# A change to a kernel

A Trainium2 kernel in Tile for eight cores. Each change is traced through the code before it is run; then its result is given, and at the end why.

## The inputs

From the reference program:

~~~python
D_MODEL = 2048
BATCH = 1
SEQ = 256
DEPTH = 2
HEAD_DIM = 128
N_A = DEPTH // 2
N_B = DEPTH - N_A
N_HEADS_A = 12
N_KV_A = 2
HPG_A = N_HEADS_A // N_KV_A
CMP_LEN = 32
CMP_STRIDE = 16
CMP_HIDDEN = 256
SLC_BLK = 64
N_SEL = 16
WIN_A = 512
Q_BLK_A = 64
DIL_CONFIGS = ((128, 1), (512, 4), (2048, 16))
N_DIL_GROUPS = len(DIL_CONFIGS)
DIL_HEADS = 4
N_KV_B = DIL_HEADS
Q_BLK_B = 128
N_MEM = 256
N_MEM_HEADS = 4
D_FF = -(-(8 * D_MODEL) // (3 * 256)) * 256
ROPE_THETA = 10000.0
EPS = 1e-6
NEG_INF = -1e30
TINY = 1e-30
A_Q = N_HEADS_A * HEAD_DIM
A_KV = 6 * N_KV_A * HEAD_DIM
A_GATE = 3 * N_HEADS_A
MEM_Q = N_MEM_HEADS * HEAD_DIM
A_IN = A_Q + A_KV + A_GATE + MEM_Q
A_OUT_IN = A_Q + MEM_Q
B_Q = N_DIL_GROUPS * DIL_HEADS * HEAD_DIM
B_IN = B_Q + MEM_Q
B_OUT_IN = DIL_HEADS * HEAD_DIM + MEM_Q
kernel_name = "yoco_nsa_dilated_mem_swiglu"
~~~

The reference program's inputs, by name, type and shape, before any split over the cores:

~~~text
x: bfloat16 [1, 256, 2048]
mem: bfloat16 [1, 256, 2048]
a_norm_attn: bfloat16 [1, 2048]
a_w_in: bfloat16 [1, 2048, 3620]
a_gate_bias: bfloat16 [1, 36]
a_cmp_pe_k: bfloat16 [1, 32, 128]
a_cmp_w1_k: bfloat16 [1, 4096, 256]
a_cmp_w2_k: bfloat16 [1, 256, 128]
a_cmp_pe_v: bfloat16 [1, 32, 128]
a_cmp_w1_v: bfloat16 [1, 4096, 256]
a_cmp_w2_v: bfloat16 [1, 256, 128]
a_norm_mem: bfloat16 [1, 2048]
a_w_mem_kv: bfloat16 [1, 2048, 1024]
a_w_out: bfloat16 [1, 2048, 2048]
a_norm_ffn: bfloat16 [1, 2048]
a_w_gate: bfloat16 [1, 2048, 5632]
a_w_up: bfloat16 [1, 2048, 5632]
a_w_down: bfloat16 [1, 5632, 2048]
kv_norm: bfloat16 [2048]
w_kv_shared: bfloat16 [2048, 1024]
b_norm_attn: bfloat16 [1, 2048]
b_w_in: bfloat16 [1, 2048, 2048]
b_norm_mem: bfloat16 [1, 2048]
b_w_mem_kv: bfloat16 [1, 2048, 1024]
b_w_out: bfloat16 [1, 1024, 2048]
b_norm_ffn: bfloat16 [1, 2048]
b_w_gate: bfloat16 [1, 2048, 5632]
b_w_up: bfloat16 [1, 2048, 5632]
b_w_down: bfloat16 [1, 5632, 2048]
final_norm: bfloat16 [2048]
~~~

## The kernel

This version passes the check below. Parts that the changes do not touch are left out, as marked.

~~~python
import numpy as np
import ml_dtypes
import concourse.bass as bass
from concourse import mybir
S8 = ("core_a", "core_b", "hbm")
BF = mybir.dt.bfloat16
H = mybir.dt.float16
HS = 1.0 / 16
F32 = mybir.dt.float32
ACT = mybir.ActivationFunctionType
OP = mybir.AluOpType
X = mybir.AxisListType.X
G8 = [list(range(8))]
D = 2048
KT = 16
T = 128
# ... lines 17 to 44 left out
MA0, MA1, MC0, MC1, MB0, MB1, MEND = 0, 128, 384, 391, 406, 406 + 384, 406 + 384 + 768
def _consts():
# ... lines 47 to 50 left out
    masks = np.zeros((8, 128, MEND), np.float32)
    for c in range(8):
        for h in range(2):
# ... lines 54 to 58 left out
            masks[c, 0:96, (MA0, MA1)[h]:(MA0, MA1)[h] + n] = np.tile(causal, (6, 1))
            nb = (NB0, NB)[h]
            ends = np.arange(nb) * 16 + 31
            cm = np.where(ends[None, :] <= t[:, None], 0.0, NEG)
            masks[c, 0:96, (MC0, MC1)[h]:(MC0, MC1)[h] + nb] = np.tile(cm, (6, 1))
            dist = t[:, None] - keys[None, :]
            for g, (w, r) in enumerate(((128, 1), (512, 4), (2048, 16))):
                ok = (dist >= 0) & (dist <= w) & (dist % r == 0)
                m = np.where(ok, 0.0, NEG)
                off = (MB0, MB1)[h] + g * n
                for hh in range(4):
                    masks[c, 32 * hh:32 * hh + 16, off:off + n] = m
# ... lines 71 to 76 left out
    hm = np.zeros((96, 6), np.float32)
    for i in range(96):
        hm[i, i // 16] = 1.0
    bf = ml_dtypes.bfloat16
    return (np.ascontiguousarray(cs.reshape(128, 512)).astype(np.float32), masks.astype(bf), flags,
            hm, np.eye(128, dtype=np.float32).astype(bf))
def kernel(tc, ins, outs):
    nc = tc.nc
    out = outs[0]
    V, A, P, PE = nc.vector, nc.scalar, nc.gpsimd, nc.tensor
    cs_np, mk_np, fl_np, hm_np, id_np = _consts()
    cs_d = nc.inline_tensor(cs_np, name="c_cs")
    mk_d = nc.inline_tensor(mk_np, name="c_masks")
    fl_d = nc.inline_tensor(fl_np, name="c_flags")
    hm_d = nc.inline_tensor(hm_np, name="c_hm")
    id_d = nc.inline_tensor(id_np, name="c_id")
    sp = nc.sync.partition_id()
    vp = nc.vector.partition_id()
    with tc.sbuf_pool(name="sb", bufs=1) as sb, tc.sbuf_pool(name="wk", bufs=2) as wk, \
            tc.psum_pool(name="ps", bufs=1) as ps, tc.manual_schedule():
        SY = mybir.DependencyInfo(mybir.DependencyClass.Sync, mybir.DependencyReason.DATA)
        chain = []
        def ld(o, i):
# ... lines 100 to 106 stand in the diff
            chain.append(d)
            return d
        def bank(name, dt=F32):
            return ps.tile([128, 512 if dt == F32 else 1024], dt, name=name, tag="b", bufs=8)
        early2 = sb.tile([128, 2 * KT * FF], BF, name="early2", tag="wgu")
        xin = [early2[:, D * h:D * h + D] for h in range(2)]
        ident = sb.tile([128, 128], BF, name="ident")
        gsrc0 = sb.tile([16, 128], BF, name="gsrc0")
        gsrc = sb.tile([86, 128], BF, name="gsrc")
        cs = sb.tile([128, 2, 256], F32, name="cs")
        fl = sb.tile([128, 6], F32, name="fl")
        gnames = ("a_norm_attn", "a_norm_mem", "kv_norm", "b_norm_attn", "b_norm_mem", "a_norm_ffn", "b_norm_ffn", "final_norm")
        def ld_gain(i):
            n = gnames[i]
            v = ins[n] if n in ("kv_norm", "final_norm") else ins[n][0]
            o = 16 * i if i < 5 else 80 + 2 * (i - 5)
            ld(gsrc[o:o + (16 if i < 5 else 2), :], v.rearrange("(k p) -> k p", p=128))
        ld(xin[0], ins["x"][0, 0:128, :])
        lds(ident[:], id_d[:, :])
        lds(gsrc0[:], ins["a_norm_attn"][0].rearrange("(k p) -> k p", p=128))
        ld(xin[1], ins["x"][0, 128:256, :])
        win = ins["a_w_in"][0].rearrange("(k p) c -> p k c", p=128)
        wkt = sb.tile([128, KT, 128], BF, name="wkt")
        ok_ = sp * 128 + ((sp + 2) // 8) * 256 + 1536
        ld(wkt[:], win[:, :, bass.ds(ok_, 128)])
        wv = sb.tile([128, KT, 64], BF, name="wv")
        ov = sp * 64 + (sp // 4) * 256 + 2304
        ld(wv[:], win[:, :, bass.ds(ov, 64)])
        ld(fl[:], fl_d[bass.ds(sp, 1)].rearrange("a p f -> p (a f)"))
        ld(cs[:].rearrange("p a t -> p (a t)"), cs_d[:, :])
        wq = sb.tile([128, KT, 256], BF, name="wq")
        oq = sp * 256 + ((sp + 2) // 8) * 1572
        ld(wq[:], win[:, :, bass.ds(oq, 256)])
# ... lines 140 to 172 stand in the diff
            src = ins[f"{l}_w_out"][0].rearrange("(k p) c -> p k c", p=128)
            for k in range(0, kt, 4):
                ldw(t[:, k:k + 4], src[:, k:k + 4])
            return t
        def new_gu(l):
            t = sb.tile([128, 2 * KT * FF], BF, name=f"wgu{l}", tag="wgu")
            return t[:].rearrange("p (k c) -> p k c", k=KT)
        def load_gu(l, t, k0, k1):
            gs = ins[f"{l}_w_gate"][0].rearrange("(k p) c -> p k c", p=128)
            us = ins[f"{l}_w_up"][0].rearrange("(k p) c -> p k c", p=128)
            for k in range(k0, k1, 2):
                ldw(t[:, k:k + 2, 0:FF], gs[:, k:k + 2])
                ldw(t[:, k:k + 2, FF:2 * FF], us[:, k:k + 2])
        def load_dn(l):
            wdt = sb.tile([128, 6, D], BF, name=f"wdown{l}", tag="wdown")
            ds_ = ins[f"{l}_w_down"][0]
            for k in range(5):
                for j in range(2):
                    ldw(wdt[:, k, 1024 * j:1024 * j + 1024], ds_[128 * k:128 * k + 128, 1024 * j:1024 * j + 1024])
            ldw(wdt[0:64, 5, :], ds_[640:704, :])
# ... lines 193 to 198 left out
        load_gu("a", wgua, 4, KT)
        identh = sb.tile([128, 128], H, name="identh")
        V.tensor_copy(identh[:], ident[:])
# ... lines 202 to 210 left out
        for h in range(2):
            V.tensor_copy(exp6[:, h].rearrange("p (a b) -> p a b", a=6), ident[0:32, 16 * h:16 * h + 16].unsqueeze(1).to_broadcast([32, 6, 16]))
        ones8 = onesf[0:8, :]
        def warm(n):
            p = bank("warm")
            for _ in range(n):
                PE.matmul(p[:, 0:512], lhsT=ident[:], rhs=ident[:].unsqueeze(1).to_broadcast([128, 4, 128]), start=True, stop=True)
# ... lines 218 to 222 left out
        def g_at_rows():
            tp = bank("tpg", BF)
# ... lines 225 to 227 left out
        def gain_rows():
            tp = bank("tpg", BF)
            PE.transpose(tp[:, 0:86], gsrc[:], ident[0:86, 0:86])
            V.tensor_copy(gains[:], tp[:, 0:86])
        _, g_mem, g_kv, g_b, g_memb = (gains[:, 16 * i:16 * i + 16] for i in range(5))
        g_ffa, g_ffb, g_fin = (gains[:, 80 + 2 * i:82 + 2 * i] for i in range(3))
        def rope_base(i, h):
            t = wk.tile([128, 2, 128], F32, name="rt", tag="rt", bufs=4)
            tok = slice(128 * h, 128 * h + 128)
            P.tensor_scalar(out=t[:, 0], in0=cs[:, 0, tok], scalar1=fl[:, 2 * i:2 * i + 1], scalar2=fl[:, 2 * i + 1:2 * i + 2],
                            op0=OP.mult, op1=OP.add)
            P.tensor_scalar(out=t[:, 1], in0=cs[:, 1, tok], scalar1=fl[:, 2 * i:2 * i + 1], scalar2=None, op0=OP.mult)
            return t
        def rope_scale(t, rb):
            V.tensor_tensor(out=t[:], in0=t[:], in1=rb.unsqueeze(1).to_broadcast([128, 2, 128]), op=OP.mult)
        def bcast_col(col, dst):
            dgf = wk.tile([128, 128], F32, name="dgf", tag="rb", bufs=1)
            V.tensor_scalar(out=dgf[:], in0=ident[:], scalar1=col, scalar2=None, op0=OP.mult)
            p = bank("rbp")
            PE.matmul(p[:, 0:128], lhsT=onesf[:], rhs=dgf[:], start=True, stop=True)
# ... lines 248 to 254 stand in the diff
        def prep_x(h):
# ... lines 256 to 262 stand in the diff
                tpx = bank("tpx", BF).rearrange("p (k t) -> p k t", k=8)
                for k in range(8):
                    PE.transpose(tpx[:, k], xin[h][:, 128 * (8 * j + k):128 * (8 * j + k) + 128], ident[:])
                banks.append(tpx)
            if h == 0:
                g_at_rows()
# ... lines 269 to 275 stand in the diff
            for k in range(k0, k1):
                V.scalar_tensor_tensor(out=xlo[:, k, tok], in0=xb[h][0][k // 8][:, k % 8], scalar=g_at[:, k:k + 1], in1=xT[:, k, tok], op0=OP.mult, op1=OP.subtract)
        def prep_r1(h):
            ss = xb[h][1]
            rc_ = sb.tile([128, 1], F32, name=f"rxc{h}")
            V.tensor_scalar(out=ss[:, 1:2], in0=ss[:, 0:1], scalar1=1.0 / D, scalar2=EPS, op0=OP.mult, op1=OP.add)
            P.tensor_tensor(out=rc_[:], in0=ss[:, 1:2], in1=mhalf[:], op=OP.pow)
            rxc[h] = rc_
        def prep_r2(h):
            rb_ = wk.tile([128, 128], F32, name=f"rxb{h}", tag=f"r{h}", bufs=1)
# ... lines 286 to 289 left out
        def blend(pst, n, dst):
            tb = wk.tile([128, 256], H, name="blt", tag="blt", bufs=1)
            A.activation(out=tb[:, 0:n * 128], in_=pst, func=ACT.Copy)
            tq = bank("tpb", H)
            for i in range(n):
                PE.transpose(tq[:, 128 * i:128 * i + 128], tb[:, 128 * i:128 * i + 128], identh[:])
            V.tensor_scalar(out=dst, in0=tq[:, 0:n * 128], scalar1=fl[:, 5:6], scalar2=None, op0=OP.mult)
            V.scalar_tensor_tensor(out=dst, in0=tb[:, 0:n * 128], scalar=fl[:, 4:5], in1=dst, op0=OP.mult, op1=OP.add)
        def fold(t, g):
            for k in range(KT):
                A.activation(out=t[:, k].bitcast(H), in_=t[:, k], func=ACT.Copy, scale=g[:, k:k + 1])
                yield
        mshs = {}
        def mem_norm_a(h):
# ... lines 304 to 310 stand in the diff
        def mem_norm_b(h):
            sh = memin[h].bitcast(H)
            V.tensor_scalar(out=sh, in0=memin[h], scalar1=mshs[h][:, 1:2], scalar2=None, op0=OP.mult)
        def mem_norm_c(h):
            tok = slice(128 * h, 128 * h + 128)
            sh = memin[h].bitcast(H)
            for j in range(2):
# ... lines 318 to 328 stand in the diff
            b = wk.tile([128, 2, 128], F32, name="rb", tag="rb", bufs=1)
            p3 = pst.rearrange("p (i t) -> p i t", i=n)
            co, si = (tab[:, j].unsqueeze(1).to_broadcast([128, n, 128]) for j in range(2))
            V.tensor_tensor(out=b[0:64, 0:n], in0=p3[64:128], in1=si[64:128], op=OP.mult)
            V.tensor_tensor(out=b[64:128, 0:n], in0=p3[0:64], in1=si[0:64], op=OP.mult)
            V.tensor_tensor(out=a[:, 0:n], in0=p3, in1=co, op=OP.mult)
            return a, b
        def bcast(cc, sem, o, i, **kw):
            inc = cc.remote_dma_broadcast_einops(o, i, remote_sem=sem, **kw)
            cc.wait_inc(sem, inc, acquire=[o])
        class Stat:
            def __init__(self, ssall, name):
                self.ss, self.name = ssall, name
            def a(self):
                p = bank("str")
                PE.matmul(p[:, 0:1], lhsT=self.ss, rhs=ones8[:, 0:1], start=True, stop=True)
                rc = wk.tile([128, 2], F32, name="rcs", tag="rc")
                V.tensor_scalar(out=rc[:, 0:1], in0=p[:, 0:1], scalar1=HS * HS / D, scalar2=HS * HS * EPS, op0=OP.mult, op1=OP.add)
                P.tensor_tensor(out=rc[:, 1:2], in0=rc[:, 0:1], in1=mhalf[:], op=OP.pow)
                self.dgf = wk.tile([128, 128], F32, name="dgf", tag="rb", bufs=1)
                V.tensor_scalar(out=self.dgf[:], in0=ident[:], scalar1=rc[:, 1:2], scalar2=None, op0=OP.mult)
            def b(self):
                self.r = wk.tile([128, 128], F32, name=self.name, tag="r" + self.name[-1], bufs=1)
                p = bank("rbp")
# ... lines 353 to 356 left out
        def send_h(cc, sems, h, gain, dst, ssdst):
            hsrc = hT[h]
            hb = wk.tile([128, 2, T], H, name="hb", tag="hb", bufs=1)
            sqt = wk.tile([128, 2, T], BF, name="sqt", tag="sqt", bufs=1)
            if gain is None:
                V.tensor_scalar(out=hb[:], in0=hsrc[:], scalar1=HS, scalar2=None, op0=OP.mult)
            else:
                for f in range(2):
                    V.tensor_scalar(out=hb[:, f], in0=hsrc[:, f], scalar1=gain[:, f:f + 1], scalar2=HS, op0=OP.mult, op1=OP.mult)
            A.activation(out=sqt[:], in_=hsrc[:], func=ACT.Square)
            bcast(cc, sems[0], dst, hb[:], repeat="R p f t -> S p R f t")
            p = bank("sts")
# ... lines 369 to 380 left out
        def gu_gen(h, w, rhs, stat):
# ... lines 382 to 390 left out
            for pr, mts in enumerate(((5, 0, 6, 1, 7), (2, 8, 3, 9), (4, 10))):
# ... lines 392 to 404 left out
                th = wk.tile([128, 2, T], F32, name="th", tag="th", bufs=1)
                U, G, W = bk["U"], bk["G"], bk.get("W")
# ... lines 407 to 434 left out
        def dn_gen(cc, dn, sems, h, wdt):
            act = acts[h]
            for f in range(2):
                part = wk.tile([128, 8, T], H, name="part", tag="part")
                for s4 in range(2):
# ... lines 440 to 450 left out
                    else:
                        V.tensor_copy(o, p[:])
                        bcast(cc, sems[f], dn[f], part[:], rearrange="R p S t -> S p R t")
# ... lines 454 to 460 left out
        def mem_attn(qpads, kvm, osend, nh0):
# ... lines 462 to 473 left out
            dg = wk.tile([128, 128], H, name="dgm", tag="dgm")
# ... lines 475 to 488 left out
        ba = {}
# ... lines 490 to 495 left out
            ba["ss", h] = xtile("a", "ss", h, [8, T], F32)
            ba["hid", h] = xtile("a", "hid", h, [128, 8, 64])
        for f in range(2):
            ba["dn", 0, f] = xtile("a", f"dn{f}", 0, [128, 8, T])
        ba["h2", 0] = xtile("a", "h2", 0, [128, 8, 2, T])
        ba["ss2", 0] = xtile("a", "ss2", 0, [8, T], F32)
        ba["mem"] = sb.tile([128, 8, 256], H, name="mem_alla", tag="mem_all")
        def run(g):
            for _ in g:
                pass
        hsil = sb.tile([128, 2, 2, 2, NB], H, name="hsil")
        pe = sb.tile([128, 8], F32, name="pe")
        mss = [sb.tile([128, 256], H, name=f"ms{l}") for l in range(2)]
        gates = sb.tile([96, 2, 2, 3], F32, name="gates")
        with tc.collective(replica_groups=G8, shared_outs=[t[:] for t in ba.values()], sems=19) as cc:
# ... lines 511 to 515 left out
            prep_lo(0, 0, 16)
# ... lines 517 to 519 left out
            def kv_mm(h):
                tok = slice(128 * h, 128 * h + 128)
                p = bank("kvp")
                for i, xx in enumerate((xT, xlo)):
                    for k in range(KT):
                        PE.matmul(p[:, 0:128], lhsT=wkt[:, k], rhs=xx[:, k, tok], start=(k == 0 and i == 0), stop=(k == KT - 1 and i == 1))
                for k in range(KT):
                    PE.matmul(p[:, 128:192], lhsT=xT[:, k, tok], rhs=wv[:, k], start=(k == 0), stop=(k == KT - 1))
                pkv[h] = p
            def kv_ev(h):
                p = pkv[h]
                kvs = wk.tile([128, 2, 128], H, name="kvs", tag="kvs")
                vs = wk.tile([128, 64], H, name="vs", tag="vs")
                a, b = rope(p[:, 0:128], 1, rta[h][0])
                V.tensor_tensor(out=a[:, 0], in0=a[:, 0], in1=b[:, 0], op=OP.add)
                A.activation(out=kvs[:, 0], in_=a[:, 0], func=ACT.Copy)
                A.activation(out=vs[:], in_=p[:, 128:192], func=ACT.Copy, scale=rxc[h][:])
                V.tensor_tensor(out=kvs[:, 1], in0=a[:, 0], in1=kvs[:, 0], op=OP.subtract)
# ... lines 538 to 547 stand in the diff
            def q_ev(h):
                p = pqa[h]
                qs = wk.tile([128, 8, 2, 2, 16], H, name="qs", tag="qs")
                a, b = rope(p[:, 0:256], 2, rta[h][1])
                V.tensor_tensor(out=a[:], in0=a[:], in1=b[:], op=OP.add)
                a4 = a[:].rearrange("p i (s t) -> p i s t", s=8)
                qv = qs[:].rearrange("p s w i t -> p w i s t")
                A.activation(out=qv[:, 0], in_=a4, func=ACT.Copy)
                V.tensor_tensor(out=qv[:, 1], in0=a4, in1=qv[:, 0], op=OP.subtract)
                bcast(cc, next(sem), ba["q", h][:], qs[:].rearrange("p s w i t -> p s (w i) t"), rearrange="R p S i t -> S p R i t")
            def gate_mm():
                xq = wk.tile([128, KT, 32], H, name="xq", tag="xq", bufs=1)
                for h in range(2):
                    V.tensor_tensor(out=xq[:, :, 16 * h:16 * h + 16], in0=xT[:, :, bass.ds(vp * 16 + 128 * h, 16)],
                                    in1=rxb[h][:, bass.ds(vp * 16, 16)].unsqueeze(1).to_broadcast([128, KT, 16]), op=OP.mult)
                p = bank("gps")
                for k in range(KT):
                    PE.matmul(p[0:32, 0:36], lhsT=xq[:, k], rhs=wg[:, k], start=(k == 0), stop=False)
                PE.matmul(p[0:32, 0:36], lhsT=ones_r[0:1, 0:32], rhs=gb[:], start=False, stop=True)
                g16 = wk.tile([32, 36], F32, name="g16", tag="g16", bufs=1)
                V.tensor_copy(g16[:], p[0:32, 0:36])
                return g16
            def gate_ev(g16):
                p = bank("gps2")
                for h in range(2):
                    PE.matmul(p[0:96, 36 * h:36 * h + 36], lhsT=exp6[:, h], rhs=g16[:], start=True, stop=True)
                gm = wk.tile([96, 4, 6, 3], F32, name="gm", tag="gm", bufs=1)
                V.tensor_tensor(out=gm[:], in0=p[0:96, 0:72].rearrange("p (g h b) -> p g h b", g=4, h=6),
                                in1=hm[:].unsqueeze(1).unsqueeze(3).to_broadcast([96, 4, 6, 3]), op=OP.mult)
                gt = gates[:].rearrange("p h g b -> p (h g) b")
                V.reduce_sum(out=gt, in_=gm[:].rearrange("p g h b -> p g b h"), axis=X)
                A.activation(out=gt, in_=gt, func=ACT.Tanh, scale=0.5)
                V.tensor_scalar(out=gt, in0=gt, scalar1=1.0, scalar2=0.5, op0=OP.add, op1=OP.mult)
            def comp_hid(h):
                kv = ba["kv", h]
                nb, b0 = (7, 0) if h == 0 else (8, 7)
                V.tensor_tensor(out=ctile[:, :, 128 * h:128 * h + 128], in0=kv[:, 0:4, 0], in1=kv[:, 0:4, 1], op=OP.add)
                xs = wk.tile([128, 4, 4, 8], H, name="xs", tag="xs", bufs=1)
                for l in range(4):
                    V.tensor_tensor(out=xs[:, l, :, 0:nb].rearrange("p (a g) b -> p a g b", a=2),
                                    in0=ctile[:, :, bass.ds(vp * 4 + (l + 16 * b0), nb, step=16)].rearrange("p (a g) b -> p a g b", a=2),
                                    in1=pe[:, l:8:4].unsqueeze(2).unsqueeze(3).to_broadcast([128, 2, 2, nb]), op=OP.add)
                p = bank("hps")
                n2 = 2 * nb
                for kvi in range(2):
                    for ht in range(2):
                        o = (2 * kvi + ht) * 16
                        for l in range(4):
                            PE.matmul(p[:, o:o + n2], lhsT=w1[:, kvi, l, 128 * ht:128 * ht + 128],
                                      rhs=xs[:, l, 2 * kvi:2 * kvi + 2, 0:nb], start=(l == 0), stop=(l == 3))
                hs = wk.tile([128, 64], H, name="hs", tag="hs", bufs=1)
                if nb == 7:
                    V.memset(hs[:], 0.0)
                V.tensor_copy(hs[:].rearrange("p (a n) -> p a n", a=4)[:, :, 0:n2], p[:, 0:64].rearrange("p (a n) -> p a n", a=4)[:, :, 0:n2])
                bcast(cc, next(sem), ba["hid", h][:], hs[:], repeat="R p f -> S p R f")
            def attn_a(h):
                qa = ba["q", h]
# ... lines 605 to 611 left out
                nb, b0 = (7, 0) if h == 0 else (8, 7)
                nblk = NB0 if h == 0 else NB
                kvt = [ba["kv", i] for i in range(nk)]
# ... lines 615 to 618 left out
                for g in range(2):
                    sc = bank("sca")
                    PE.matmul(sc[0:96, 0:2 * n], lhsT=ident[0:96, 0:96], rhs=masks[0:96, moff:moff + n].unsqueeze(1).to_broadcast([96, 2, n]), start=True, stop=False)
                    for br in range(2):
                        for kt in range(nk):
                            o = br * n + kt * 128
                            for a_, b_ in ((0, 0), (0, 1), (1, 0)):
                                PE.matmul(sc[0:96, o:o + 128], lhsT=ql[g][a_], rhs=kvt[kt][:, 4 + 2 * br + g, b_], start=False, stop=(br == 1 and kt == nk - 1 and a_ == 1))
                    scs.append(sc)
                yield
# ... lines 629 to 644 stand in the diff
                        PE.matmul(p[:, 16 * g:16 * g + nblk], lhsT=w2[:, 0, ht], rhs=hsil[:, 0, ht, g, 0:nblk], start=(ht == 0), stop=(ht == 1))
                    for ht in range(2):
                        PE.matmul(p[0:nblk, 64 + 128 * g:192 + 128 * g], lhsT=hsil[:, 1, ht, g, 0:nblk], rhs=w2[:, 1, ht], start=(ht == 0), stop=(ht == 1))
                kc = wk.tile([128, 2, 16], H, name="kc", tag="kc")
                vc = wk.tile([16, 256], H, name="vc", tag="vc")
                V.tensor_scalar(out=kc[:, :, 0:nblk], in0=p[:, 0:32].rearrange("p (g b) -> p g b", g=2)[:, :, 0:nblk], scalar1=0.5, scalar2=None, op0=OP.mult)
                sc2 = bank("sc2")
                for g in range(2):
                    o = 16 * g
                    PE.matmul(sc2[0:96, o:o + nblk], lhsT=ident[0:96, 0:96], rhs=masks[0:96, coff:coff + nblk], start=True, stop=False)
                    for w in range(2):
                        PE.matmul(sc2[0:96, o:o + nblk], lhsT=ql[g][w], rhs=kc[:, g, 0:nblk], start=False, stop=(w == 1))
                V.tensor_scalar(out=vc[0:nblk, :], in0=p[0:nblk, 64:320], scalar1=0.5, scalar2=None, op0=OP.mult)
                yield
                V.reduce_max(out=mx[:, :, 0], in_=sc2[0:96, 0:32].rearrange("p (g b) -> p g b", g=2)[:, :, 0:nblk], axis=X)
                V.tensor_scalar(out=ng, in0=st[:, 0:6], scalar1=-1e20, scalar2=-SCALE, op0=OP.max, op1=OP.mult)
# ... lines 661 to 663 left out
                for g in range(2):
                    pr = prt[:, g]
                    for br in range(2):
                        A.activation(out=pr[:, br, 0:n], in_=scs[g][0:96, br * n:br * n + n], func=ACT.Exp, scale=SCALE, bias=ng[:, 3 * g + 1 + br:3 * g + 2 + br], accum_out=den[:, 3 * g + 1 + br:3 * g + 2 + br])
                    A.activation(out=pc[:, g, 0:nblk], in_=sc2[0:96, 16 * g:16 * g + nblk], func=ACT.Exp, scale=SCALE, bias=ng[:, 3 * g:3 * g + 1], accum_out=den[:, 3 * g:3 * g + 1])
                    prs.append(pr)
                yield
                V.tensor_scalar(out=den, in0=den, scalar1=TINY, scalar2=None, op0=OP.max)
                V.reciprocal(out=sca, in_=den)
                V.tensor_tensor(out=sca, in0=sca, in1=gates[:, h].rearrange("p g b -> p (g b)"), op=OP.mult)
                V.tensor_scalar(out=sca, in0=sca, scalar1=1.0, scalar2=None, op0=OP.min)
                dgs, pts = [], []
# ... lines 676 to 683 stand in the diff
                            i = br * nk + kt
                            PE.matmul(pt[:, 96 * i:96 * i + 96], lhsT=prs[g][:, br, 128 * kt:128 * kt + 128], rhs=dg[:, 1 + br], start=True, stop=True)
                    PE.matmul(pt2[0:nblk, 96 * g:96 * g + 96], lhsT=pc[:, g, 0:nblk], rhs=dg[:, 0], start=True, stop=True)
                    pq = wk.tile([128, 4, 96], H, name="pts", tag="pts")
                    A.activation(out=pq[:, 0:2 * nk].rearrange("p a b -> p (a b)"), in_=pt[:, 0:192 * nk], func=ACT.Copy)
                    pts.append(pq)
                yield
                pcs = wk.tile([16, 192], H, name="pcs", tag="pcs", bufs=1)
                V.tensor_copy(pcs[0:nblk], pt2[0:nblk, 0:192])
                po = bank("poa")
                for g in range(2):
                    og = po[:, 96 * g:96 * g + 96]
                    for br in range(2):
                        for kt in range(nk):
                            i = br * nk + kt
                            r0 = 2 * g + 4 * br
                            PE.matmul(og, lhsT=ba["v", kt][:, r0:r0 + 2].rearrange("p r f -> p (r f)"), rhs=pts[g][:, i], start=(i == 0), stop=False)
                    PE.matmul(og, lhsT=vc[0:nblk, 128 * g:128 * g + 128], rhs=pcs[0:nblk, 96 * g:96 * g + 96], start=False, stop=True)
                yield
                V.tensor_copy(os_[:, 0:12, :].rearrange("p a b -> p (a b)"), po[:, 0:192])
            osa = [sb.tile([128, 16, 16], H, name=f"osend{h}") for h in range(2)]
            def attn_a_mem(h):
                yield from mem_attn([qpad[h][:, 0], qpad[h][:, 1]], ba["mem"], osa[h], 12)
            def steps(g, n):
                for _ in range(n):
                    next(g)
            def weave(main, side, every):
                for i, _ in enumerate(main):
                    if i % every == every - 1:
# ... lines 713 to 753 stand in the diff
            next(m0)
            next(a1)
            next(m0)
            next(a0)
            next(m0)
            next(a0)
            next(a1)
# ... lines 761 to 774 stand in the diff
            out_proj(0, ba["o", 0], wouta, 16)
            send_h(cc, [next(sem), next(sem)], 0, g_ffa, ba["hg", 0][:], ba["ss", 0][:])
            next(m1)
            next(a1)
            run(a1)
            run(m1)
            bcast(cc, next(sem), ba["o", 1][:], osa[1][:], repeat="R p n t -> S p R n t")
            def fold_b():
                fk, fq = fold(wkvb, g_kv), fold(winb, g_b)
                while True:
                    n = [next(f, 0) for f in (fk, fq, fq)]
                    if 0 in n:
                        run(fk)
                        run(fq)
                        return
# ... lines 790 to 799 stand in the diff
            weave(dn_gen(cc, [t[:] for t in dna], [next(sem), next(sem)], 0, wdna), fb, 1)
            G = gu_gen(1, wgua, ba["hg", 1], sA[1])
            for _ in range(4):
                next(G)
                next(fb, None)
            dn_fin(dna, 0)
            send_h(cc, [next(sem), next(sem)], 0, None, ba["h2", 0][:], ba["ss2", 0][:])
            for _ in range(5):
                next(G)
                next(fb, None)
            run(fb)
        bb = {}
        for f in range(2):
            bb["dna", f] = xtile("a", f"dn{f}", 1, [128, 8, T])
        bb["h2a"] = xtile("a", "h2", 1, [128, 8, 2, T])
        bb["ss2a"] = xtile("a", "ss2", 1, [8, T], F32)
        bb["o"] = sb.tile([128, 2, 8, 8, 16], H, name="o_allb", tag="w1")
        for h in range(2):
            bb["q", h] = xtile("b", "q", h, [128, 8, 2, 16])
            bb["kv", h] = sb.tile([128, 8, 128], H, name=f"kv_allb{h}", tag=f"dn{h}_all0")
            bb["hg", h] = sb.tile([128, 8, 2, T], H, name=f"hg_allb{h}", tag=f"o_all{h}")
            bb["ss", h] = sb.tile([8, T], F32, name=f"ss_allb{h}", tag=f"ss_all{h}")
            bb["dn", h] = sb.tile([128, 2, 8, T], H, name=f"dn_allb{h}", tag=f"kv_all{h}")
            bb["h2", h] = sb.tile([128, 8, 2, T], H, name=f"h2_allb{h}", tag=("hg_all0", "h2_all0")[h])
            bb["ss2", h] = sb.tile([8, T], F32, name=f"ss2_allb{h}", tag=("ss2_all0", "ss2_b1")[h])
        bb["mem"] = sb.tile([128, 8, 256], H, name="mem_allb", tag="mem_all")
        sB = [Stat(ba["ss2", 0][:], "rB0"), Stat(bb["ss2a"][:], "rB1")]
        h2a = [ba["h2", 0], bb["h2a"]]
        pk, pq = {}, {}
        def mm_k(h):
            hin = h2a[h]
            pk[h] = bank("kvb")
            for k in range(KT):
                PE.matmul(pk[h][:, 0:128], lhsT=wkvb[:, k].bitcast(H), rhs=hin[:, k // 2, k % 2], start=(k == 0), stop=(k == KT - 1))
        def mm_q(h):
            hin = h2a[h]
            pq[h] = bank("qb")
            for i in range(2):
                for k in range(KT):
                    PE.matmul(pq[h][:, 128 * i:128 * i + 128], lhsT=winb[:, k, 128 * i:128 * i + 128].bitcast(H), rhs=hin[:, k // 2, k % 2], start=(k == 0), stop=(k == KT - 1))
# ... lines 840 to 855 left out
        def attn_b(h):
# ... lines 857 to 887 left out
            dg = wk.tile([128, 128], H, name="dgm", tag="dgm")
# ... lines 889 to 912 left out
        with tc.collective(replica_groups=G8, shared_outs=[t[:] for t in bb.values()], sems=23) as cc:
# ... lines 914 to 918 left out
            bcast(cc, next(sem), bb["mem"][:], mss[1][:], repeat="R p f -> S p R f")
# ... lines 920 to 941 left out
            send_h(cc, [next(sem), next(sem)], 0, g_ffb, bb["hg", 0][:], bb["ss", 0][:])
            next(b1)
            sF = [Stat(bb["ss", h][:], f"rA{h}") for h in range(2)]
            G = gu_gen(0, wgub, bb["hg", 0], sF[0])
# ... lines 946 to 958 left out
            send_h(cc, [next(sem), next(sem)], 1, g_ffb, bb["hg", 1][:], bb["ss", 1][:])
            run(Dn)
            G = gu_gen(1, wgub, bb["hg", 1], sF[1])
# ... lines 962 to 966 left out
            def final(h):
# ... lines 968 to 972 left out
                for j in range(2):
                    tpx = bank("tpf", H).rearrange("p (k t) -> p k t", k=8)
# ... lines 975 to 990 left out
~~~

## The check

Each version is built for the chip and then run in the instruction-level simulator with its race detector on. The run must end, and the outputs must be finite and agree with the reference within bounds. A version can fail by a data race, a semaphore race, a deadlock, NaN or inf, wrong values, a read of memory that it has not written, or a refusal by the build. The simulator fills memory that was never written with NaN and refuses most reads of bytes that still belong to an earlier tile. Tile gives a tile its slot at its first write; tiles of one tag take their slots in the order in which the code first writes them, while other ready work may be reordered; a deadlock over slots is found when the kernel is built.

## Change 1, to the kernel above

~~~diff
--- before.py
+++ after.py
@@ -100,7 +100,7 @@
             return nc.sync.dma_start(out=o, in_=i)
         def lds(o, i):
             return nc.scalar.dma_start(out=o, in_=i)
-        def ldw(o, i, depth=3):
+        def ldw(o, i, depth=2):
             d = nc.sync.dma_start(out=o, in_=i)
             if len(chain) >= depth:
                 tc.add_manual_dep(d.ins, chain[-depth].ins.name, SY, reason="paced load")
@@ -140,33 +140,35 @@
         early = sb.tile([128, 6 * D], H, name="early", tag="wdown")
         memin = [early[:, 8192 + 2048 * h:10240 + 2048 * h].bitcast(BF) for h in range(2)]
         for h in range(2):
-            ld(memin[h], ins["mem"][0, 128 * h:128 * h + 128, :])
+            ldw(memin[h], ins["mem"][0, 128 * h:128 * h + 128, :])
         pes = sb.tile([8, 128], BF, name="pes")
-        ld(pes[0:4, :], ins["a_cmp_pe_k"][0])
-        ld(pes[4:8, :], ins["a_cmp_pe_v"][0])
+        ldw(pes[0:4, :], ins["a_cmp_pe_k"][0])
+        ldw(pes[4:8, :], ins["a_cmp_pe_v"][0])
         for i in range(4):
             ld_gain(i)
         xo = wk.tile([128, 2, 256], BF, name="xo", tag="qc")
-        ld(xo[:], ins["x"][0, :, bass.ds(sp * 256, 256)].rearrange("(t p) c -> p t c", p=128))
+        ldw(xo[:], ins["x"][0, :, bass.ds(sp * 256, 256)].rearrange("(t p) c -> p t c", p=128))
         w1 = sb.tile([128, 2, 4, 256], BF, name="w1")
         w2 = sb.tile([128, 2, 2, 128], BF, name="w2")
         for i, n in enumerate("kv"):
-            ld(w1[:, i], ins[f"a_cmp_w1_{n}"][0].rearrange("(l p) c -> p l c", p=128))
+            ldw(w1[:, i], ins[f"a_cmp_w1_{n}"][0].rearrange("(l p) c -> p l c", p=128))
         wg = sb.tile([128, KT, 36], BF, name="wg")
-        ld(wg[:], win[:, :, 3072:3108])
+        ldw(wg[:], win[:, :, 3072:3108])
         gb = sb.tile([1, 36], BF, name="gb")
-        ld(gb[:], ins["a_gate_bias"][:, :])
+        ldw(gb[:], ins["a_gate_bias"][:, :])
         hm = sb.tile([96, 6], F32, name="hm")
-        ld(hm[:], hm_d[:, :])
+        ldw(hm[:], hm_d[:, :])
         masks = sb.tile([128, MEND], BF, name="masks")
-        ld(masks[:, 0:MB0], mk_d[bass.ds(sp, 1)].rearrange("a p f -> p (a f)")[:, 0:MB0])
+        ldw(masks[:, 0:MB0], mk_d[bass.ds(sp, 1)].rearrange("a p f -> p (a f)")[:, 0:MB0])
         for i, n in enumerate("kv"):
-            ld(w2[:, i], ins[f"a_cmp_w2_{n}"][0].rearrange("(t p) c -> p t c", p=128))
+            ldw(w2[:, i], ins[f"a_cmp_w2_{n}"][0].rearrange("(t p) c -> p t c", p=128))
         for i in range(4, 8):
             ld_gain(i)
         wmem = [sb.tile([128, KT, 128], BF, name="wmema", tag="wmem"), sb.tile([128, KT, 128], BF, name="wmemb", tag="wkt")]
         def load_wmem(l):
-            ldw(wmem[l][:], ins["ab"[l] + "_w_mem_kv"][0].rearrange("(k p) c -> p k c", p=128))
+            src = ins["ab"[l] + "_w_mem_kv"][0].rearrange("(k p) c -> p k c", p=128)
+            for k in range(0, KT, 4):
+                ldw(wmem[l][:, k:k + 4], src[:, k:k + 4])
         def load_wout(l):
             kt = 16 if l == "a" else 8
             t = sb.tile([128, kt, 256], BF, name=f"wout{l}", tag="wq")
@@ -248,7 +250,11 @@
             V.tensor_copy(dst, p[:, 0:128])
         xT = sb.tile([128, KT, 256], H, name="xT", tag="xT")
         xlo = early[:, 0:4096].rearrange("p (k t) -> p k t", k=KT)
-        memT = early[:, 4096:8192].rearrange("p (k t) -> p k t", k=KT)
+        sqj = early[:, 4096:6144]
+        mT0 = sb.tile([128, KT, 128], H, name="mT0", tag="h2_all1")
+        mT1 = [sb.tile([128, 8, 128], H, name=f"mT1{j}", tag=f"dn{j}_all1") for j in range(2)]
+        def mT(h, j):
+            return mT0[:, 8 * j:8 * j + 8] if h == 0 else mT1[j][:]
         ctile = early[:, 8192:10240].bitcast(F32).rearrange("p (a t) -> p a t", a=4)
         hT = [sb.tile([128, 2, T], F32, name=f"hT{h}") for h in range(2)]
         rxb, rxc, xb, rta = {}, {}, {}, {}
@@ -256,7 +262,7 @@
             tok = slice(128 * h, 128 * h + 128)
             ss = wk.tile([128, 4], F32, name="ssx")
             if h == 0:
-                V.scalar_tensor_tensor(out=memT[:, :, tok], in0=xin[h].rearrange("p (k t) -> p k t", k=KT), scalar=1.0,
+                V.scalar_tensor_tensor(out=sqj.rearrange("p (k t) -> p k t", k=KT), in0=xin[h].rearrange("p (k t) -> p k t", k=KT), scalar=1.0,
                                        in1=xin[h].rearrange("p (k t) -> p k t", k=KT), op0=OP.mult, op1=OP.mult, accum_out=ss[:, 0:1])
             banks = []
             for j in range(2):
@@ -269,7 +275,7 @@
             for k in range(KT):
                 A.activation(out=xT[:, k, tok], in_=banks[k // 8][:, k % 8], func=ACT.Copy, scale=g_at[:, k:k + 1])
             if h == 1:
-                A.activation(out=memT[:, :, tok], in_=xin[h].rearrange("p (k t) -> p k t", k=KT), func=ACT.Square, accum_out=ss[:, 0:1])
+                A.activation(out=sqj.rearrange("p (k t) -> p k t", k=KT), in_=xin[h].rearrange("p (k t) -> p k t", k=KT), func=ACT.Square, accum_out=ss[:, 0:1])
             xb[h] = (banks, ss)
         def prep_lo(h, k0, k1):
             tok = slice(128 * h, 128 * h + 128)
@@ -304,7 +310,7 @@
             tok = slice(128 * h, 128 * h + 128)
             src = memin[h]
             ss = wk.tile([128, 2], F32, name="ss")
-            A.activation(out=memT[:, :, tok], in_=src.rearrange("p (k t) -> p k t", k=KT), func=ACT.Square, accum_out=ss[:, 0:1])
+            A.activation(out=sqj.rearrange("p (k t) -> p k t", k=KT), in_=src.rearrange("p (k t) -> p k t", k=KT), func=ACT.Square, accum_out=ss[:, 0:1])
             V.tensor_scalar(out=ss[:, 1:2], in0=ss[:, 0:1], scalar1=1.0 / D, scalar2=EPS, op0=OP.mult, op1=OP.add)
             P.tensor_tensor(out=ss[:, 1:2], in0=ss[:, 1:2], in1=mhalf[:], op=OP.pow)
             mshs[h] = ss
@@ -318,11 +324,12 @@
                 tpx = bank("tph", H).rearrange("p (k t) -> p k t", k=8)
                 for k in range(8):
                     PE.transpose(tpx[:, k], sh[:, 128 * (8 * j + k):128 * (8 * j + k) + 128], identh[:])
-                A.activation(out=memT[:, 8 * j:8 * j + 8, tok], in_=tpx, func=ACT.Copy)
+                A.activation(out=mT(h, j), in_=tpx, func=ACT.Copy)
         def mem_kv(l, dst):
             p = bank("mkv")
             for k in range(KT):
-                PE.matmul(p[:, 0:256], lhsT=wmem[l][:, k].bitcast(H), rhs=memT[:, k], start=(k == 0), stop=(k == KT - 1))
+                for h in range(2):
+                    PE.matmul(p[:, 128 * h:128 * h + 128], lhsT=wmem[l][:, k].bitcast(H), rhs=mT(h, k // 8)[:, k % 8], start=(k == 0 and h == 0), stop=(k == KT - 1 and h == 1))
             blend(p[:, 0:256], 2, dst)
         def rope(pst, n, tab):
             a = wk.tile([128, 2, 128], F32, name="ra", tag="ra")
@@ -538,10 +545,12 @@
                 bcast(cc, next(sem), ba["kv", h][:], kvs[:], repeat="R p w f -> S p R w f")
                 bcast(cc, next(sem), ba["v", h][:], vs[:], repeat="R p f -> S p R f")
             pqa = {}
-            def q_mm(h):
+            def q_mm(h, heads=(0, 1)):
                 tok = slice(128 * h, 128 * h + 128)
-                p = pqa[h] = bank("qp")
-                for i in range(2):
+                if 0 in heads:
+                    pqa[h] = bank("qp")
+                p = pqa[h]
+                for i in heads:
                     for j, xx in enumerate((xT, xlo)):
                         for k in range(KT):
                             PE.matmul(p[:, 128 * i:128 * i + 128], lhsT=wq[:, k, 128 * i:128 * i + 128], rhs=xx[:, k, tok], start=(k == 0 and j == 0), stop=(k == KT - 1 and j == 1))
@@ -629,16 +638,17 @@
                 st = wk.tile([96, 24], F32, name="sta", tag="sta")
                 mx = st[:, 0:6].rearrange("p (g b) -> p g b", g=2)
                 ng, den, sca = st[:, 6:12], st[:, 12:18], st[:, 18:24]
+                hr = bank("hr")
+                for rr in range(8):
+                    PE.matmul(hr[:, 0:64], lhsT=identh[:], rhs=ba["hid", h][:, rr], start=(rr == 0), stop=(rr == 7))
+                th = wk.tile([128, 64], F32, name="thc", tag="thc", bufs=1)
+                A.activation(out=th[:], in_=hr[:, 0:64], func=ACT.Tanh, scale=0.5)
                 for g in range(2):
                     V.reduce_max(out=mx[:, g, 1:3], in_=scs[g][0:96, 0:2 * n].rearrange("p (a n) -> p a n", a=2), axis=X)
-                hr = wk.tile([128, 64], F32, name="hr", tag="hr")
-                V.reduce_sum(out=hr[:], in_=ba["hid", h][:].rearrange("p r f -> p f r"), axis=X)
-                th = wk.tile([128, 64], F32, name="thc", tag="thc", bufs=1)
-                A.activation(out=th[:], in_=hr[:], func=ACT.Tanh, scale=0.5)
                 for g in range(2):
                     V.scalar_tensor_tensor(out=hsil[:].rearrange("p a t g b -> p (a t) g b")[:, :, g, b0:b0 + nb],
                                            in0=th[:].rearrange("p (a n) -> p a n", a=4)[:, :, g * nb:g * nb + nb], scalar=1.0,
-                                           in1=hr[:].rearrange("p (a n) -> p a n", a=4)[:, :, g * nb:g * nb + nb], op0=OP.add, op1=OP.mult)
+                                           in1=hr[:, 0:64].rearrange("p (a n) -> p a n", a=4)[:, :, g * nb:g * nb + nb], op0=OP.add, op1=OP.mult)
                 p = bank("cps")
                 for g in range(2):
                     for ht in range(2):
@@ -676,8 +686,8 @@
                 pt2 = bank("ptc")
                 for g in range(2):
                     dg = wk.tile([96, 3, 96], H, name="dg", tag="dg")
-                    for br in (1, 2, 0):
-                        V.tensor_scalar(out=dg[:, br], in0=identh[0:96, 0:96], scalar1=sca[:, 3 * g + br:3 * g + br + 1], scalar2=None, op0=OP.mult)
+                    V.tensor_tensor(out=dg[:], in0=identh[0:96, 0:96].unsqueeze(1).to_broadcast([96, 3, 96]),
+                                    in1=sca[:, 3 * g:3 * g + 3].unsqueeze(2).to_broadcast([96, 3, 96]), op=OP.mult)
                     pt = bank("pta")
                     for br in range(2):
                         for kt in range(nk):
@@ -713,41 +723,43 @@
                         next(side, None)
             kv_mm(0)
             prep_r2(0)
-            prep_lo(1, 0, 16)
+            prep_lo(1, 0, 8)
+            kv_ev(0)
+            prep_lo(1, 8, 16)
             prep_r1(1)
-            kv_ev(0)
             kv_mm(1)
             prep_r2(1)
             mem_norm_a(0)
             mem_norm_a(1)
             kv_ev(1)
-            gain_rows()
+            q_mm(0)
+            q_ev(0)
+            q_mm(1, (0,))
             tp = bank("tpp", BF)
             PE.transpose(tp[:, 0:8], pes[:], ident[0:8, 0:8])
             V.tensor_copy(pe[:], tp[:, 0:8])
+            comp_hid(0)
+            q_mm(1, (1,))
+            g16 = gate_mm()
+            mem_norm_b(0)
+            mem_norm_b(1)
+            q_ev(1)
+            comp_hid(1)
+            gain_rows()
+            for h in range(2):
+                mem_norm_c(h)
+            gate_ev(g16)
             for h in range(2):
                 tpx = bank("tpx", BF).rearrange("p (k t) -> p k t", k=8)
                 for f in range(2):
                     PE.transpose(tpx[:, f], xo[:, h, 128 * f:128 * f + 128], ident[:])
                 V.tensor_copy(hT[h][:], tpx[:, 0:2])
-            mem_norm_b(0)
-            mem_norm_b(1)
-            q_mm(0)
-            mem_norm_c(0)
-            q_ev(0)
-            g16 = gate_mm()
-            q_mm(1)
+            a0, a1, m0, m1 = attn_a(0), attn_a(1), attn_a_mem(0), attn_a_mem(1)
+            next(a0)
             run(fold(wmem[0], g_mem))
-            comp_hid(0)
-            mem_norm_c(1)
-            gate_ev(g16)
-            q_ev(1)
-            comp_hid(1)
             mem_kv(0, mss[0][:])
             bcast(cc, next(sem), ba["mem"][:], mss[0][:], repeat="R p f -> S p R f")
             rtb = [(rope_base(2, h), rope_base(0, h)) for h in range(2)]
-            a0, a1, m0, m1 = attn_a(0), attn_a(1), attn_a_mem(0), attn_a_mem(1)
-            next(a0)
             next(a0)
             next(a1)
             next(a0)
@@ -761,14 +773,14 @@
             run(a0)
             run(m0)
             bcast(cc, next(sem), ba["o", 0][:], osa[0][:], repeat="R p n t -> S p R n t")
-            run(fold(wmem[1], g_memb))
-            mem_kv(1, mss[1][:])
             wdna = load_dn("a")
             ld(masks[:, MB0:], mk_d[bass.ds(sp, 1)].rearrange("a p f -> p (a f)")[:, MB0:])
             winb = sb.tile([128, KT, 256], BF, name="winb", tag="xT")
-            ldw(winb[:], ins["b_w_in"][0].rearrange("(k p) c -> p k c", p=128))
+            for k in range(0, KT, 4):
+                ldw(winb[:, k:k + 4], ins["b_w_in"][0].rearrange("(k p) c -> p k c", p=128)[:, k:k + 4])
             wkvb = sb.tile([128, KT, 128], BF, name="wkvb", tag="wkt")
-            ldw(wkvb[:], ins["w_kv_shared"].rearrange("(k p) c -> p k c", p=128))
+            for k in range(0, KT, 4):
+                ldw(wkvb[:, k:k + 4], ins["w_kv_shared"].rearrange("(k p) c -> p k c", p=128)[:, k:k + 4])
             next(m1)
             next(a1)
             next(m1)
@@ -790,10 +802,15 @@
                     yield
             sA = [Stat(ba["ss", h][:], f"rA{h}") for h in range(2)]
             G = gu_gen(0, wgua, ba["hg", 0], sA[0])
-            steps(G, 4)
+            steps(G, 3)
             out_proj(1, ba["o", 1], wouta, 16)
             send_h(cc, [next(sem), next(sem)], 1, g_ffa, ba["hg", 1][:], ba["ss", 1][:])
-            run(G)
+            fm = fold(wmem[1], g_memb)
+            for _ in G:
+                next(fm, None)
+                next(fm, None)
+            run(fm)
+            mem_kv(1, mss[1][:])
             woutb = load_wout("b")
             dna = [ba["dn", 0, f] for f in range(2)]
             fb = fold_b()
~~~

### Trace

1. Hunks in order.
 - `ldw` default depth goes from 3 to 2.
 - `memin`, `pes`, `xo`, `w1`, `wg`, `gb`, `hm`, `masks` and `w2` loads become paced. `load_wmem` splits into four pieces.
 - `memT` leaves `early` for `mT0` (tag `h2_all1`) and `mT1` (tags `dn0_all1`, `dn1_all1`). `sqj` = `early[:, 4096:6144]` becomes the scratch for squares.
 - `prep_x`, `mem_norm_a` and `mem_norm_c` use the new names. `mem_kv` makes two matmuls per k.
 - `q_mm` gets `heads`.
 - `attn_a` sums `hid` on TensorE into bank `hr`, and `dg` becomes one `tensor_tensor`.
 - The opening sequence is reordered: `comp_hid`, `mem_norm_b`, `mem_norm_c`, `gain_rows`, `fold`.
 - `fold(wmem[1])` and `mem_kv(1)` move behind the `winb` and `wkvb` loads and beside `G`. `winb` and `wkvb` split.

2. Pacing. With depth 2, each load depends on `chain[-2]`, a load issued earlier. The edges all point backwards in code, so pacing alone makes no cycle. The pieces k = 0, 4, 8, 12 cover 16 rows of k. This closes.

3. New tiles. `mT0` is 16·128·2 = 4096 bytes per partition, and `h2` `[128, 8, 2, T]` is also 4096. `mT1[j]` is 2048, as is `dn`. `bb["h2a"]` and `bb["dna", f]` are the later users, shared in the second collective, while `mem_kv(1)` ends in the first. `xtile`'s tag text is left out, but `tag=f"dn{h}_all0"` elsewhere shows the form. `mem_norm_c` writes all of `mT(h, j)` for h, j in 0, 1 before `mem_kv(0)`. No unwritten read appears.

4. `mem_kv` accumulation. `start` is set only at k = 0, h = 0. Does h = 1 then add to stale data? The Trainium skill's PSUM page says that the first flagged matmul clears the bits of the whole bank, and a matmul without the flag overwrites where the bit is clear. Columns 128:256 are overwritten at k = 0 and accumulated for k = 1 to 15. This is right.

5. `hr` in PSUM. Eight matmuls of `identh` with `ba["hid", h][:, rr]` sum the eight parts in fp32. The Tanh reads PSUM on ScalarE. The `scalar_tensor_tensor` takes `th` from SBUF and one input from PSUM, within the limit of one PSUM tensor input. The new `dg` has output `[96, 3, 96]` and both inputs broadcast to that shape, both in SBUF at partition 0. Column `br` gets `sca[3g+br]`, as before. These close.

6. `wkvb` shares tag `wkt` with `wmemb`, and its load is now written before `fold(wmem[1])` and `mem_kv(1)`. Does this deadlock? The load waits for `wmemb`'s last reader. That reader needs `wmemb` (an earlier load), `mT`, gains and the work of `G`; none of it reads `wkvb`, whose first reader `fold_b` comes after. The next printed loads on that queue, `woutb`, also come after. `load_gu("a", wgua, 4, KT)` already has this form: tag `wgu` is written in code before `prep_x` reads `xin`. No cycle shows in the printed lines.

7. `early` (tag `wdown`) against `load_dn("a")`. `mem_kv(1)` no longer reads `early`, and the other printed users come before `wdna`. Good.

8. The opening order, against the layout of `early`. In 16-bit columns: `xlo` 0:4096, `sqj` 4096:6144, `memin[0]` 8192:10240, `memin[1]` 10240:12288, and `ctile = early[:, 8192:10240].bitcast(F32)`. So `ctile` lies exactly on `memin[0]`. Is `memin[0]` dead when `comp_hid(0)` writes it?
 - Before the change: `mem_norm_b(0)`, then `mem_norm_c(0)` transposes `memin[0]` out, and only later `comp_hid(0)`. That was safe.
 - After: `mem_norm_a(0)`, `mem_norm_a(1)`, ..., `comp_hid(0)`, ..., `mem_norm_b(0)`, ..., `comp_hid(1)`, ..., `mem_norm_c(0)`.
 `mem_norm_a(0)` takes only the sum of squares, so the data of `memin[0]` is still needed.

9. Following the bytes.
 - `comp_hid(0)` writes `ctile[:, :, 0:128]`: for a = 0 to 3, 16-bit columns 8192+512a to 8192+512a+255 hold fp32 words. Half of memory rows 0 to 127 is lost in every partition.
 - `mem_norm_b(0)` runs `V.tensor_scalar(out=sh, in0=memin[0], ...)`, reading those words as bf16 pairs. The low half of an fp32 word is mantissa. The value is fp16 high part plus fp16 residual, so these low bits are well filled, and read as bf16 they give an almost arbitrary exponent. Multiplied by the row's scale and stored as fp16, many exceed 65504 and become inf; an all-ones exponent gives inf or NaN directly.
 - `comp_hid(1)` then writes `ctile[:, :, 128:256]`, the remaining half. Its `xs` reads begin at token l + 4·vp + 112, so some fall in tokens 112 to 127, which `mem_norm_b(0)` has just rewritten as fp16 pairs. The compression hidden layer is damaged too.
 - `mem_norm_c(0)` transposes `sh`: half scaled garbage, half raw fp32 words read as fp16, where an exponent field of 31 is again inf or NaN.

10. Does ordering save it, or make it a race? All are accesses to the single tile `early`, and Tile orders overlapping accesses in code order. The overwrite is therefore ordered and certain, and no race follows. The bytes belong to the same tile and are written, so no stale-tile or unwritten-read refusal follows either.

11. Spread. `mT(0, j)` feeds every `rhs` of `mem_kv(0)` for memory tokens 0 to 127. Products of inf with weights of both signs sum to NaN in PSUM. `blend` copies that into `mss[0]`, and the broadcast carries it to all cores' memory attention. `mem_kv(1)` reads the same `mT`.

12. Remaining places. `pe` is written before `comp_hid(0)`. `gain_rows` comes before `fold(wmem[0], g_mem)`. `q_mm(1, (0,))` allocates the bank that `q_mm(1, (1,))` fills, with only a few banks taken between. These close.

13. Weighing. One fault is certain on every schedule: `ctile` overwrites `memin[0]` before it is normalised and transposed. fp32 halves reinterpreted as 16-bit floats make inf and NaN far more likely than merely finite wrong values. A slot deadlock over `wkt` is a remote second. The forecast is NaN or inf on the way, with finite wrong values as the alternative.

Verdict before the run: it produces NaN or inf (chance of passing: 3 in 100).

### Result

The version produced NaN or inf.

~~~text
concourse.bass_interp.WorkerFailure: Worker process crashed during simulation: 1 (exit code 1), 2 (exit code 1), 3 (exit code 1), 4 (exit code 1), 5 (exit code 1), 6 (exit code 1), 7 (exit code 1), 8 (exit code 1)
Worker 1 raised bass_rust.NonfiniteError: early_127 has 246 nan elements, 0.093841552734375%
(The other workers' errors are in this exception's `raised`, and on stderr.)
~~~

## Trying a fix

Steps 8 and 9 found it: `early_127` is `early`. 246 is 0.0938 % of 262144, the 128·2048 elements of `memin[0]`. The repair must separate `ctile` from it; columns 6144:8192, vacated by `memT`, fit exactly and keep the new order.

~~~diff
--- before.py
+++ after.py
@@ -256,5 +256,5 @@
         def mT(h, j):
             return mT0[:, 8 * j:8 * j + 8] if h == 0 else mT1[j][:]
-        ctile = early[:, 8192:10240].bitcast(F32).rearrange("p (a t) -> p a t", a=4)
+        ctile = early[:, 6144:8192].bitcast(F32).rearrange("p (a t) -> p a t", a=4)
         hT = [sb.tile([128, 2, T], F32, name=f"hT{h}") for h in range(2)]
         rxb, rxc, xb, rta = {}, {}, {}, {}
~~~

`xlo` ends at 4096, `sqj` at 6144, `ctile` then takes 2048 columns (4·256 fp32 words) and ends at 8192, where `memin[0]` begins. No space is added, and fp32 alignment holds. Both `comp_hid` calls keep their data, as do `mem_norm_b` and `mem_norm_c`. The risk is a second fault hidden so far around `hr`, `wkvb` or the `mT` tags, partly in left-out lines. A pass is likely. Chance of passing: 85 in 100.

The patched version passed the check.

The pass confirms that moving `ctile` off `memin[0]` is enough in the simulator, and it shows no second fault behind the first; the patched version was not run on a chip. The patch cures the fault: it adds no order and no space, and keeps the new call order and every other part of change 1. The try's "must separate" is too strict: putting these calls back in their old order would remove the fault too, but would take back that part of the change. `hr`, the `mT` tags and the paced loads ran only together, so none of them is proven alone.

## Why change 1 failed

The deciding rule comes from the code: a view may overwrite bytes only after the last read of the data in them. `ctile` and `memin[0]` shared the same columns of `early` before the change too, but there `mem_norm_c(0)` had already transposed the data out when `comp_hid(0)` wrote. Only that call order protected these lines. A chip would be harmed too: the overwrite is in program order, so the normalised memory would be corrupt there as well (not run).

The trace in hindsight. Steps 8 and 9 decided it, with the right cause. Step 2 is false in "each load depends on `chain[-2]`": `if len(chain) >= depth` gives the first two paced loads no edge. Step 1 is inexact in placing `mem_kv(1)` beside `G`: only the fold runs there, and `mem_kv(1)` comes after `run(fm)`. Step 3 rests on left-out tag text of `xtile`. The patched version passed with `winb`, `wkvb`, `mT0` and `mT1` unchanged, so its build settles the slot deadlock of step 6, and its run in the simulator the tile sharing of step 3.

To carry over. When a change reorders calls around hand-carved slices of one tile, list the column range of each view and check that no view is written before the last read of the data that another view holds in the same bytes; Tile keeps code order and will not object.
